# A change to a kernel

A Trainium2 kernel in Tile. Each change is traced through the code before it is run; then its result is given, and at the end why.

## The reference

~~~python
import jax, jax.numpy as jnp
from jax import lax
import numpy as np
D_MODEL = 1024
BATCH = 1
SEQ = 1024
DEPTH = 1
N_HEADS = 8
HEAD_DIM = 64
ATTN_WIDTH = N_HEADS * HEAD_DIM
IDX_HEADS = 8
IDX_DIM = 64
TOPK_MAX = 256
Q_BLOCK = 64
POOL_WIDTH = D_MODEL - ATTN_WIDTH
POOL_WINDOWS = (2, 4, 8, 16)
N_POOL_GROUPS = len(POOL_WINDOWS)
POOL_GROUP_DIM = POOL_WIDTH // N_POOL_GROUPS
D_FF = -(-8 * D_MODEL // (3 * 256)) * 256
ROPE_THETA = 10000.0
LN_EPS = 1e-5
ALPHA = (2.0 * DEPTH) ** 0.25
BETA = (8.0 * DEPTH) ** -0.25
N_MOD = 6
IN_SPLITS = (ATTN_WIDTH, ATTN_WIDTH, ATTN_WIDTH, POOL_WIDTH,
             IDX_HEADS * IDX_DIM, IDX_DIM, IDX_HEADS)
W_IN_COLS = sum(IN_SPLITS)
kernel_name = "hymba_dsa_pool_deepnorm_adaln"
def layer_norm(x, g, b):
    xf = x.astype(jnp.float32)
    mu = jnp.mean(xf, axis=-1, keepdims=True)
    var = jnp.mean(jnp.square(xf - mu), axis=-1, keepdims=True)
    y = (xf - mu) * lax.rsqrt(var + LN_EPS)
    return (y * g.astype(jnp.float32) + b.astype(jnp.float32)).astype(x.dtype)
def rope(x, pos):
    d = x.shape[-1]
    inv_freq = ROPE_THETA ** (-jnp.arange(0, d, 2, dtype=jnp.float32) / d)
    ang = pos[:, None] * inv_freq[None, :]
    cos = jnp.cos(ang)[None, :, None, :]
    sin = jnp.sin(ang)[None, :, None, :]
    xf = x.astype(jnp.float32)
    x1, x2 = jnp.split(xf, 2, axis=-1)
    out = jnp.concatenate([x1 * cos - x2 * sin, x2 * cos + x1 * sin], axis=-1)
    return out.astype(x.dtype)
def dsa_sparse_attention(q, k, v, iq, ik, iw):
    B, S = q.shape[0], q.shape[1]
    k_sel = min(TOPK_MAX, S // 4)
    nblk = S // Q_BLOCK
    pos_k = jnp.arange(S)
    ik_f = ik.astype(jnp.float32)
    def to_blocks(a):
        return a.reshape((B, nblk, Q_BLOCK) + a.shape[2:]).swapaxes(0, 1)
    def one_block(args):
        qb, iqb, iwb, t0 = args
        pos_q = t0 + jnp.arange(Q_BLOCK)
        causal = pos_k[None, :] <= pos_q[:, None]
        logits = jnp.einsum('bqhd,bsd->bqhs', iqb.astype(jnp.float32), ik_f) * (IDX_DIM ** -0.5)
        w = iwb.astype(jnp.float32) * (IDX_HEADS ** -0.5)
        score = jnp.einsum('bqh,bqhs->bqs', w, jax.nn.relu(logits))
        score = jnp.where(causal[None], score, -jnp.inf)
        _, idx = lax.top_k(score, k_sel)
        kg = jax.vmap(lambda kb, ib: kb[ib])(k, idx)
        vg = jax.vmap(lambda vb, ib: vb[ib])(v, idx)
        valid = idx <= pos_q[None, :, None]
        s = jnp.einsum('bqhd,bqkhd->bhqk', qb.astype(jnp.float32),
                       kg.astype(jnp.float32)) * (HEAD_DIM ** -0.5)
        s = jnp.where(valid[:, None], s, -jnp.inf)
        p = jax.nn.softmax(s, axis=-1)
        o = jnp.einsum('bhqk,bqkhd->bqhd', p, vg.astype(jnp.float32))
        return o.astype(q.dtype)
    starts = jnp.arange(nblk, dtype=jnp.int32) * Q_BLOCK
    out = lax.map(one_block, (to_blocks(q), to_blocks(iq), to_blocks(iw), starts))
    return out.swapaxes(0, 1).reshape(B, S, N_HEADS * HEAD_DIM)
def causal_multiscale_pool(u):
    B, S = u.shape[0], u.shape[1]
    ug = u.reshape(B, S, N_POOL_GROUPS, POOL_GROUP_DIM).astype(jnp.float32)
    cs = jnp.concatenate([jnp.zeros((B, 1, N_POOL_GROUPS, POOL_GROUP_DIM), jnp.float32),
                          jnp.cumsum(ug, axis=1)], axis=1)
    t = jnp.arange(S)
    outs = []
    for g, win in enumerate(POOL_WINDOWS):
        start = jnp.maximum(t + 1 - win, 0)
        sums = cs[:, t + 1, g] - cs[:, start, g]
        cnt = (t + 1 - start).astype(jnp.float32)
        outs.append(sums / cnt[None, :, None])
    pooled = jnp.stack(outs, axis=2)
    return (pooled - ug).astype(u.dtype)
def hybrid_mixer(h, w_in, w_pool, pool_scale, w_o):
    B, S = h.shape[0], h.shape[1]
    proj = h @ w_in
    offs = list(np.cumsum(IN_SPLITS)[:-1])
    q, k, v, u, iq, ik, iw = jnp.split(proj, offs, axis=-1)
    pos = jnp.arange(S, dtype=jnp.float32)
    q = rope(q.reshape(B, S, N_HEADS, HEAD_DIM), pos)
    k = rope(k.reshape(B, S, N_HEADS, HEAD_DIM), pos)
    v = v.reshape(B, S, N_HEADS, HEAD_DIM)
    iq = rope(iq.reshape(B, S, IDX_HEADS, IDX_DIM), pos)
    ik = rope(ik[:, :, None, :], pos)[:, :, 0, :]
    attn = dsa_sparse_attention(q, k, v, iq, ik, iw)
    pooled = causal_multiscale_pool(u)
    pool_out = jnp.einsum('bsgc,gcd->bsgd', pooled, w_pool).reshape(B, S, POOL_WIDTH) * pool_scale
    return jnp.concatenate([attn, pool_out], axis=-1) @ w_o
def swiglu(h, w_gate, w_up, w_down):
    return (jax.nn.silu(h @ w_gate) * (h @ w_up)) @ w_down
def setup_inputs(seed: int = 0) -> dict:
    key = jax.random.key(seed)
    ks = jax.random.split(key, 16)
    f32 = jnp.float32
    x = jax.random.normal(ks[0], (BATCH, SEQ, D_MODEL), f32)
    c = jax.random.normal(ks[1], (BATCH, D_MODEL), f32)
    w_mod = jax.random.normal(ks[2], (DEPTH, D_MODEL, N_MOD * D_MODEL), f32) * (0.5 * D_MODEL ** -0.5)
    b_mod = 0.02 * jax.random.normal(ks[3], (DEPTH, N_MOD * D_MODEL), f32)
    col_scale = np.concatenate([
        np.full(ATTN_WIDTH, 1.0), np.full(ATTN_WIDTH, 1.0),
        np.full(ATTN_WIDTH, BETA), np.full(POOL_WIDTH, BETA),
        np.full(IDX_HEADS * IDX_DIM, 1.0), np.full(IDX_DIM, 1.0), np.full(IDX_HEADS, 1.0)
    ]).astype(np.float32) * (D_MODEL ** -0.5)
    w_in = jax.random.normal(ks[4], (DEPTH, D_MODEL, W_IN_COLS), f32) * jnp.asarray(col_scale)
    w_pool = jax.random.normal(ks[5], (DEPTH, N_POOL_GROUPS, POOL_GROUP_DIM, POOL_GROUP_DIM), f32) * (POOL_GROUP_DIM ** -0.5)
    pool_scale = 1.0 + 0.1 * jax.random.normal(ks[6], (DEPTH, POOL_WIDTH), f32)
    w_o = jax.random.normal(ks[7], (DEPTH, D_MODEL, D_MODEL), f32) * (BETA * D_MODEL ** -0.5)
    ln1_g = 1.0 + 0.02 * jax.random.normal(ks[8], (DEPTH, D_MODEL), f32)
    ln1_b = 0.02 * jax.random.normal(ks[9], (DEPTH, D_MODEL), f32)
    w_gate = jax.random.normal(ks[10], (DEPTH, D_MODEL, D_FF), f32) * (D_MODEL ** -0.5)
    w_up = jax.random.normal(ks[11], (DEPTH, D_MODEL, D_FF), f32) * (BETA * D_MODEL ** -0.5)
    w_down = jax.random.normal(ks[12], (DEPTH, D_FF, D_MODEL), f32) * (BETA * D_FF ** -0.5)
    ln2_g = 1.0 + 0.02 * jax.random.normal(ks[13], (DEPTH, D_MODEL), f32)
    ln2_b = 0.02 * jax.random.normal(ks[14], (DEPTH, D_MODEL), f32)
    return {"x": x, "c": c, "w_mod": w_mod, "b_mod": b_mod, "w_in": w_in,
            "w_pool": w_pool, "pool_scale": pool_scale, "w_o": w_o,
            "ln1_g": ln1_g, "ln1_b": ln1_b, "w_gate": w_gate, "w_up": w_up,
            "w_down": w_down, "ln2_g": ln2_g, "ln2_b": ln2_b}
def reference(x, c, w_mod, b_mod, w_in, w_pool, pool_scale, w_o,
              ln1_g, ln1_b, w_gate, w_up, w_down, ln2_g, ln2_b):
    for l in range(DEPTH):
        mod = jax.nn.silu(c) @ w_mod[l] + b_mod[l]
        shift1, scale1, gate1, shift2, scale2, gate2 = [m[:, None, :] for m in jnp.split(mod, N_MOD, axis=-1)]
        h = x * (1.0 + scale1) + shift1
        mix = hybrid_mixer(h, w_in[l], w_pool[l], pool_scale[l], w_o[l])
        x = layer_norm(ALPHA * x + gate1 * mix, ln1_g[l], ln1_b[l])
        h = x * (1.0 + scale2) + shift2
        ffn = swiglu(h, w_gate[l], w_up[l], w_down[l])
        x = layer_norm(ALPHA * x + gate2 * ffn, ln2_g[l], ln2_b[l])
    return x
_drawn_inputs = setup_inputs
def setup_inputs(seed=0):
    import zlib
    import numpy as np
    out = dict(_drawn_inputs(seed))
    spreads = {}
    factors = {'b_mod': 8.0,
     'pool_scale': 8.0,
     'ln1_g': 8.841,
     'ln1_b': 8.357,
     'ln2_g': 7.54,
     'ln2_b': 7.87}
    for name, (base, spread) in spreads.items():
        noise = np.random.default_rng([zlib.crc32(name.encode()), seed]).standard_normal(out[name].shape)
        drawn = base * np.exp(spread * noise) if base else spread * noise
        out[name] = __import__('jax').numpy.asarray(drawn.astype(out[name].dtype))
    for name, factor in factors.items():
        out[name] = (out[name] * factor).astype(out[name].dtype)
    return out
~~~

## The kernel

This version passes the check below. Parts that the changes do not touch are left out, as marked.

~~~python
import math
from contextlib import ExitStack
import numpy as np
import concourse.bass as bass
import concourse.tile as tile
from concourse import mybir
from concourse.masks import make_identity
from concourse._compat import with_exitstack
F32 = mybir.dt.float32
F32R = mybir.dt.float32r
I32 = mybir.dt.int32
I16 = mybir.dt.int16
U16 = mybir.dt.uint16
BF16 = mybir.dt.bfloat16
AF = mybir.ActivationFunctionType
ALU = mybir.AluOpType
P = 128
S = 1024
D = 1024
NT = S // P
KT = D // P
NH = 8
HD = 64
TOPK = 256
FF = 2816
NFP = FF // P // 2
ALPHA = 2.0 ** 0.25
LN_EPS = 1e-5
WINDOWS = (2, 4, 8, 16)
BIG = 1.0e30
NEG = -3.0e38
NOT_TAKEN = -(2.0 ** 100)
TILES_A = [[4, 3], [2]]
TILES_V = [7, 6, 5]
PIN = "VAG"
W_POOL = (1, 3)
AHEAD = 2
AHEAD_SMALL = 2
NORM = 2
NORM_SMALL = 2
STEP_ORDER = "SPNT"
COPY_N = 4
COPY_V = (0,)
START_A = 5
MODS = (8, 2)
Q_AT = ((1, 0), (2, 0))
WARM = 66
SLACK = {"V": 0.3, "A": 0.4}
SYNC = 0.06
UPDATE = "G"
POOL_AT = 3
LEAD = 4
REGION_G = ((1, 2, 4, 5, 6), (1, 2, 4, 5, 6), (1, 2, 4, 6), (1, 2, 4, 6))
ACT_G = ("A11", "A22", "S2", "S3")
SUM_G = ("S2", "S3", "S4")
DOWN_AT = "gdgdgdggdgdgdd"
AFF_G = (7, 5, 3, 1)
LAST_V = 2
MID = ((3, 0), (3, 0.5), (3, 1), (2, 0), (2, 0.5), (2, 1), (1, 0), (0, 0))
def f_(ap):
    return ap.bitcast(F32)
class Times:
    GRAIN = 64
    def __init__(self):
        self.sbuf = [np.zeros(4096), np.full(4096, " "), np.zeros(4096), np.full(4096, " ")]
        self.psum, self.prev = {}, {}
        self.dma = 0.0
        self.fill = None
    def place(self, ap):
        if ap.name in self.prev or ap.name in self.psum:
            p = self.psum.setdefault(ap.name, [np.zeros(2), np.full(2, " "), np.zeros(2), np.full(2, " ")])
            o = ap.offset % 1024
            return p, slice(o // 512, (o + ap.shape[-1] - 1) // 512 + 1) if len(ap.shape) == 2 else slice(0, 2)
        rng = getattr(ap.tensor, "manual_sbuf_range", None)
# ... lines 75 to 87 left out
    def ready(self, q, outs, ins):
        t = 0.0
        for aps, kinds in ((outs, (0, 2)), (ins, (0,))):
            for ap in aps:
                if (p := self.place(ap)) is not None:
                    for k in kinds:
                        t = max(t, (p[0][k][p[1]] + SYNC * (p[0][k + 1][p[1]] != q)).max())
                    old = self.prev.get(ap.name)
                    if k == 2 and old in self.psum:
                        t = max(t, self.psum[old][2].max() + SYNC)
        return t
    def done(self, q, outs, ins, t):
        for aps, k in ((ins, 2), (outs, 0)):
            for ap in aps:
                if (p := self.place(ap)) is not None:
                    p[0][k][p[1]] = np.maximum(p[0][k][p[1]], t) if k else t
                    p[0][k + 1][p[1]] = q
class Queue:
    def __init__(self, tc, eng, name, pinned, times):
        self.tc, self.eng, self.name, self.pinned, self.times, self.t = tc, eng, name, pinned, times, 0.0
    def cost(self, op, out, k):
        n = 1
        for s_ in out.shape[1:]:
            n *= s_
        if self.name == "T":
            return 0.107 if op == "transpose" else max(n, 60) / 2400
        if self.name == "A":
            return max(0.19, 0.05 + n * 0.00088) + (0.09 if "accum_out" in k else 0)
        if self.name == "G":
            return 0.12 + n * {"tensor_tensor": 0.00225, "scalar_tensor_tensor": 0.0014}.get(op, 0.00125)
        if out.dtype in (BF16, I16, U16) and op in ("tensor_scalar", "tensor_tensor", "tensor_copy"):
            return 0.07 + n * (0.00065 if "accum_out" in k or op == "tensor_tensor" else 0.0003)
        return 0.07 + n * (0.00053 if op == "tensor_scalar" else 0.00106)
    def __getattr__(self, op):
        f = getattr(self.eng, op)
        def call(*a, **k):
# ... lines 124 to 135 left out
            if aps:
                at = max(self.t, tm.ready(self.name, outs, ins))
                self.t = at + self.cost(op, aps[0], k)
                tm.done(self.name, outs, ins, self.t)
            if self.name in self.pinned:
                self.tc.keep_in_program_order(ins_)
            return ins_
# ... lines 143 to 150 left out
):
    nc = tc.nc
    pinned, times = set(), Times()
    V, A, G, T, SP = (Queue(tc, e, n, pinned, times) for e, n in
                      ((nc.vector, "V"), (nc.scalar, "A"), (nc.gpsimd, "G"), (nc.tensor, "T"), (nc.sync, "S")))
    area, at = {}, (nc.sbuf_base + 31) // 32 * 32
    for nm_, words in (("H", 16384), ("K", 8192), ("V", 8192), ("W", 8192), ("X", 8640), ("C", 1280),
                       ("R", 3072), ("G", 1024), ("T", 2048)):
        area[nm_] = at
        at += 4 * words
    nc.alloc_sbuf_tensor("arena", [P, (at - nc.sbuf_base) // 4], F32)
    ps2 = ctx.enter_context(tc.tile_pool(name="ps2", bufs=2, space=bass.MemoryType.PSUM))
    ps1 = ctx.enter_context(tc.tile_pool(name="ps1", bufs=4, space=bass.MemoryType.PSUM))
    def buf(where, off, n, name, dt=F32):
        return nc.alloc_sbuf_tensor_at(f"{name}_{where}{off}", [P, n], dt, offset=area[where] + 4 * off).ap()
    n_ps = [0]
    ps_ring = {"ps1": [], "ps2": []}
    def ps_tile(pool, tag, n, depth, nm):
        n_ps[0] += 1
        t = pool.tile([P, n], F32, tag=tag, name=f"{nm}_{n_ps[0]}")
        ring = ps_ring[tag]
        times.prev[t[:, 0:n].name] = ring[-depth] if len(ring) >= depth else None
        ring.append(t[:, 0:n].name)
        return t
    def psA(nm="pa"):
        return ps_tile(ps1, "ps1", 512, 4, nm)
    def psB(nm="pb"):
        return ps_tile(ps2, "ps2", 1024, 2, nm)
    hT = [buf("H", k * 2048, 2048, "hT", F32R) for k in range(KT)]
    WS = [buf("W", k * 2048, 2048, "ws", F32R) for k in range(4)]
    RAW = [buf("R", i * 1024, 1024, "raw") for i in range(3)]
    GR = buf("G", 0, 1024, "gr")
    XS = buf("X", 0, 4224, "score")
    C = buf("C", 0, 768, "const")
    co = [0]
    def const(n):
        a = C[:, co[0] : co[0] + n]
        co[0] += n
        assert co[0] <= 768
        return a
# ... lines 191 to 210 left out
    def raw_slot():
        n_raw[0] += 1
        return RAW[(n_raw[0] - 1) % 3]
    def split(dst, raw, n, lo_eng=None):
        A.activation(dst[:, 0:n], raw, AF.Copy)
        (lo_eng or V).tensor_tensor(dst[:, n : 2 * n], raw, f_(dst[:, 0:n]), ALU.subtract)
    def load_w(dst, src, lo_eng=None):
        raw = raw_slot()
        SP.dma_start(raw, src)
        split(dst, raw, 1024, lo_eng)
    def hh(k, lo, t0, n):
        b = 1024 if lo else 0
        return hT[k][:, b + t0 : b + t0 + n]
    def ww(k, lo, c0, n):
        b = (1024 if lo else 0) + (k % 2) * 512
        return WS[k // 2][:, b + c0 : b + c0 + n]
    SPLITS = ((0, 0), (0, 1), (1, 0))
    def mm_k(ps, lhs, rhs, ks):
        for k in ks:
            for m, (a, b) in enumerate(SPLITS):
                T.matmul(ps, lhs(k, a), rhs(k, b), start=(k == 0 and m == 0), stop=(k == KT - 1 and m == 2))
# ... lines 232 to 250 left out
    def wikk(k, lo):
        b = (576 if lo else 0) + k * 72
        return wik[:, b : b + 72]
    def dot(wm, col):
        V.tensor_tensor_reduce(wm, wm, srow, 1.0, 0.0, ALU.mult, ALU.add, col)
# ... lines 256 to 291 left out
    V.tensor_tensor(silc, silc, ccol, ALU.mult)
    def rope(eng, dst, tmp, src, cosv, sinv):
        sv = src.rearrange("p n (two d) -> p n two d", two=2)
        tv = tmp.rearrange("p n (two d) -> p n two d", two=2)
        s4 = sinv.rearrange("p n (two d) -> p n two d", two=2)
        eng.tensor_tensor(tv, sv[:, :, ::-1, :], s4, ALU.mult)
        eng.tensor_tensor(dst, src, cosv, ALU.mult)
        eng.tensor_tensor(dst, dst, tmp, ALU.add)
    def bc(ap, n):
        return ap.unsqueeze(1).to_broadcast([P, n, 64])
    v3 = lambda ap: ap.rearrange("p (n d) -> p n d", d=64)
    def rope_tok(eng, raw, tmp, t):
        rope(eng, v3(raw), v3(tmp), v3(raw), bc(csv[:, t, 0, :], 8), bc(csv[:, t, 1, :], 8))
# ... lines 305 to 312 left out
    def rope_pool(t, pp):
        raw = rbr[:, (n_rb[0] % 3) * 512 : (n_rb[0] % 3) * 512 + 512]
        n_rb[0] += 1
        A.activation(raw, pp, AF.Copy)
        rope_tok(G, raw, ptmp, t)
        return raw
    def proj_pieces(t, w0=0):
        pp = psA("pj")
        def piece(k0):
            return lambda: mm_k(pp, lambda k, a: hh(k, a, t * P, P), lambda k, b: ww(k, b, 0, 512), [k0, k0 + 1])
        return pp, [piece(k0) for k0 in range(0, KT, 2)]
    q_spill = []
    raws = {}
    def q_evac(t, pp):
        q_spill.append((t, rope_pool(t, pp)))
    def q_flush(keep):
        while len(q_spill) > keep:
            t, raw = q_spill.pop(0)
            SP.dma_start(q_d[t], raw)
    def iq_take(i):
        A.activation(iqraw[:, (i - 2) * 512 : (i - 1) * 512], psq[i], AF.Copy)
    def iq_raw(i):
        return iqraw[:, (i - 2) * 512 : (i - 1) * 512]
# ... lines 336 to 338 left out
    MRING = [buf("T", 0, 1024, "modraw"), buf("T", 1024, 1024, "modraw"), buf("X", 6528, 1024, "modraw"),
             buf("V", 7168, 1024, "modraw")]
    n_m = [0]
    def mring():
        n_m[0] += 1
        return MRING[n_m[0] % 4]
    def gate_acc(row, acc, ring, ahead):
        slots = []
        def load(k):
            if k < KT:
                wm = ring()
                SP.dma_start(wm, wmg_in[row, k])
                slots.append(wm)
# ... lines 352 to 361 left out
    def kept(op, *a):
        own = "V" not in pinned
        pinned.add("V")
        getattr(V, op)(*a)
        if own:
            pinned.discard("V")
# ... lines 368 to 372 left out
        def load(u):
            if u < 16:
                SP.dma_start(ring[u % 3], wmc_in[u // 8, u % 8])
# ... lines 376 to 449 left out
    rrr = buf("K", 4096, 4096, "relu")
    def q_transpose(src):
        pt = psA("qT")
        for pr in range(4):
            T.transpose(pt[:, pr * P : (pr + 1) * P], src[:, pr * P : (pr + 1) * P], ident)
        return pt
    def q_operands(pt, qa, ql):
        pv = pt.rearrange("p (r t) -> p r t", t=P)
        qv = qa.rearrange("p (r e t) -> p r e t", e=2, t=P)
        A.activation(qv[0:64, :, 0, :], pv[0:64], AF.Copy)
        A.activation(qv[64:128, :, 1, :], pv[64:128], AF.Copy)
        A.activation(qv[64:128, :, 0, :], pv[0:64], AF.Copy)
        A.activation(qv[0:64, :, 1, :], pv[64:128], AF.Copy)
        lv = ql.rearrange("p (r t) -> p r t", t=P)
        V.tensor_tensor(lv[0:64], pv[0:64], f_(qv[0:64, :, 0, :]), ALU.subtract)
        V.tensor_tensor(lv[64:128], pv[64:128], f_(qv[64:128, :, 1, :]), ALU.subtract)
    def chunks(n):
        return [(c, min(512, n - c)) for c in range(0, n, 512)]
    def scores_pair(ps_e, ps_o, qa, ql, pr, kE, kO, n):
        for ps_, e, ks in ((ps_e, 0, kE), (ps_o, 1, kO)):
            for c0, w in chunks(n):
                T.matmul(ps_[:, c0 : c0 + w], qa[:, (2 * pr + e) * P : (2 * pr + e + 1) * P], ks[:, c0 : c0 + w],
                         start=True, stop=False)
        for c0, w in chunks(n):
            for ps_, e, ks in ((ps_e, 0, kE), (ps_o, 1, kO)):
                rows = slice(64 * e, 64 * e + 64)
                T.matmul(ps_[:, c0 : c0 + w], ql[rows, pr * P : (pr + 1) * P], ks[rows, c0 : c0 + w],
                         start=False, stop=True)
# ... lines 478 to 487 left out
    def iq_ops(i):
        return qa2[:, (i % 2) * 1024 : (i % 2) * 1024 + 1024], ql2[:, (i % 2) * 512 : (i % 2) * 512 + 512]
# ... lines 490 to 498 left out
    def score(i):
        return XS[:, s_off[i] : s_off[i] + P * (i + 1)]
# ... lines 501 to 504 left out
    def junkd(i):
        return junks.get(i, junk7)[:, 0 : P * (i + 1)]
# ... lines 507 to 515 left out
    def bisect(tiles, cols, on_act):
# ... lines 517 to 522 left out
        def trash(i):
            return (ja if on_act else junkd(i))[:, 0 : P * (i + 1)]
# ... lines 525 to 542 left out
        sum_w = sum(w_(i) for i in tiles)
        def search_v(bits, base, low):
            V.memset(cand, float(1 << (bits - 1)))
            for b in range(bits - 1, -1, -1):
                yield "V", 0.35 + 0.72 * sum_w
                for m, i in enumerate(tiles):
                    dt = U16 if low else I16
                    V.tensor_scalar(trash(i).bitcast(dt), kv[i].bitcast(dt), one(cand, m), one(base, m),
                                    ALU.is_ge, ALU.add, accum_out=one(cntc, m))
                V.tensor_scalar(pr, cntc, 0.0, float(1 << b), ALU.is_ge, ALU.mult)
                off = -float(1 << (b - 1)) if b > 0 else -1.0
                V.scalar_tensor_tensor(cand, pr, off, cand, ALU.add, ALU.add)
        def search_a(bits, low):
            V.memset(cand, 0.5 - float(1 << (bits - 1)))
            for b in range(bits - 1, -1, -1):
# ... lines 558 to 610 left out
    def open_stream(*a):
        pinned.update(PIN)
        b = bisect(*a)
        streams.append([T.t, next(b), b])
        times.fill = fill
    def start(st):
        return max(st[0], queues[st[1][0]].t)
    def advance(st):
        fill, times.fill = times.fill, None
        q = queues[st[1][0]]
        try:
            st[1] = next(st[2])
        except StopIteration:
            streams.remove(st)
        st[0] = q.t
        times.fill = fill
    def need(i):
        while i not in biased:
            advance(min(streams, key=start))
    def fill(q, until):
        while True:
            todo = [st for st in streams if (st[1][0] == q.name and start(st) + st[1][1] <= until + SLACK.get(q.name, 0.0))
                    or (st[1][0] == "G" and start(st) < until)]
            if not todo:
                return
            advance(min(todo, key=start))
    n_rr = [0]
    qt = [1, None, []]
    def q_piece():
        if not qt[2]:
            if qt[0] >= NT:
                return
            qt[1], qt[2] = proj_pieces(qt[0])
        qt[2].pop(0)()
        if not qt[2]:
            qpend.append((qt[0], qt[1]))
            qt[0] += 1
# ... lines 648 to 677 left out
        G.affine_select(dg, dg, pattern=[[-1, P]], compare_op=ALU.is_ge, fill=NEG, base=0, channel_multiplier=1)
# ... lines 679 to 682 left out
    PADW = 1040
    ub = [buf("V", i * PADW, PADW, "ub") for i in range(3)] + [buf("V", 7152, PADW, "ub")]
    phi, plo = buf("V", 3120, 1024, "phi", F32R), buf("V", 4144, 1024, "plo", F32R)
    KR = buf("K", 0, 8192, "kr", F32R)
    VF = [buf("V", q * 2048, 2048, "vf") for q in range(2)]
    kst = KR.rearrange("p (h s) -> p h s", s=S)
    vst = [v.rearrange("p (t h d) -> p t h d", h=NH, d=HD) for v in VF]
    def u_mm(g, c):
        pp = psA("u")
        mm_k(pp, lambda k, b: ww(k, b, g * P, P), lambda k, a: hh(k, a, c * 512, 512), range(KT))
        return pp
# ... lines 694 to 707 left out
    def u_split(g):
        cur, own = u_cur[g]
        V.scalar_tensor_tensor(cur[:, 16:PADW], cur[:, 16:PADW], 1.0 / WINDOWS[g], own[:, 16:PADW], ALU.mult, ALU.subtract)
        A.activation(phi, cur[:, 16:PADW], AF.Copy)
    def u_split2(g):
        cur, own = u_cur[g]
        V.tensor_tensor(plo, cur[:, 16:PADW], f_(phi), ALU.subtract)
    pouts = [buf("K", q * 1024, 1024, "pout") for q in range(2)]
    def u_pool(g):
        pout = pouts[g % 2]
        po = [psA("po"), psA("po")]
        for c in range(2):
            c0 = slice(c * 512, (c + 1) * 512)
            for n_, (wl, xs) in enumerate(((0, phi), (512, phi), (0, plo))):
                T.matmul(po[c], wps[:, wl + g * P : wl + (g + 1) * P], xs[:, c0], start=n_ == 0, stop=n_ == 2)
        for c in range(2):
            A.activation(pout[:, c * 512 : (c + 1) * 512], po[c], AF.Copy, scale=pscale[:, g : g + 1])
        SP.dma_start(pool_d[g], pout)
    def k_transpose(t, raw):
        pt = psA("kT")
        for pr in range(4):
            T.transpose(pt[:, pr * P : (pr + 1) * P], raw[:, pr * P : (pr + 1) * P], ident)
        pv = pt.rearrange("p (r t) -> p r t", t=P)
        kv = kst[:, :, t * P : (t + 1) * P].rearrange("p (r e) t -> p r e t", e=2)
        A.activation(kv[0:64, :, 0, :], pv[0:64], AF.Copy)
        A.activation(kv[64:128, :, 1, :], pv[64:128], AF.Copy)
        V.tensor_tensor(kv[64:128, :, 0, :], pv[0:64], f_(kv[0:64, :, 0, :]), ALU.subtract)
        V.tensor_tensor(kv[0:64, :, 1, :], pv[64:128], f_(kv[64:128, :, 1, :]), ALU.subtract)
    def v_take(t, pp):
        A.activation(vst[t // 4][:, t % 4], v3(pp), AF.Copy)
    def gate_fin(dst, acc, row, base):
        SP.dma_start(base, bg_in[row : row + 1, :].to_broadcast([P, 1024]))
        for c in range(2):
            pm = psA("gt")
            cc = slice(c * 512, (c + 1) * 512)
            T.matmul(pm, ones, acc[:, cc], start=True, stop=True)
            V.tensor_tensor(dst[:, cc], base[:, cc], pm, ALU.add)
    def w_loads(w_in):
        for kp in range(3):
            raws[kp] = raw_slot()
            SP.dma_start(raws[kp], w_in[kp])
        raws[3] = w_in
    def w_split(kp):
        split(WS[kp], raws[kp], 1024, G if kp in W_POOL else V)
        if kp == 0:
            raws[3], w_in = raw_slot(), raws[3]
            SP.dma_start(raws[3], w_in[3])
    late = {}
    def at_(slot, f):
        late.setdefault(slot, []).append(f)
# ... lines 758 to 771 left out
    def u_f(g, c):
        return lambda pp, ks: mm_k(pp, lambda k, b: ww(k, b, g * P, P), lambda k, a: hh(k, a, c * 512, 512), ks)
    def t_f(t):
        return lambda pp, ks: mm_k(pp, lambda k, a: hh(k, a, t * P, P), lambda k, b: ww(k, b, 0, 512), ks)
    def take(t, pp, slot):
        raw = rope_pool(t, pp)
        at_(slot, lambda: k_transpose(t, raw))
    groups = [("u", g, c) for g in (3, 2, 1, 0) for c in range(2)] + [("k", t, 0) for t in range(NT)] + [("v", t, 0) for t in range(NT)]
    PAIRS = (0, 6, 8, 14, 16)
    held, pair = {}, None
    for n_, (kind, a, b) in enumerate(groups):
# ... lines 783 to 819 left out
    def stat_cols(n):
        o = n_st[0]
        n_st[0] = (o + n) % 128 if o + n + n <= 128 else 0
        return stat[0][:, o : o + n]
# ... lines 824 to 830 left out
    def q_load(i):
        raw = raw_slot()[:, 0:512]
        SP.dma_start(raw, q_d[i])
        return raw
    def q_make(i, raw, pt=None):
        b = qab[i]
        qops[i] = (b[:, 0:1024], b[:, 1024:1536])
        q_operands(pt if pt is not None else q_transpose(raw), *qops[i])
    for s_ in (last, last + 1):
# ... lines 840 to 847 left out
    def cat_slot(g):
        return WS[g]
# ... lines 850 to 852 left out
    def u_scores(u):
        g, pr, i = u
        n = P * (i + 1)
        qa, ql = qops[i]
        if n <= 512:
            both = psB("s")
            pse, pso = both[:, 0:512], both[:, 512:1024]
        else:
            pse, pso = psB("s"), psB("s")
        scores_pair(pse, pso, qa, ql, pr, kst[:, 2 * pr, :], kst[:, 2 * pr + 1, :], n)
        live[u] = [pse, pso]
# ... lines 864 to 880 left out
    def u_norm(u):
        o_, sums = live[u]
        V.reciprocal(sums, sums)
        for sm, su in o_:
            G.tensor_scalar(sm, sm, su, 0.0, ALU.mult, ALU.add)
# ... lines 886 to 902 left out
    def pair_pv(g, pr):
        po = psA("o")
        J = 2 * g + 1
        for m, j in enumerate([0] + [J] + list(range(1, J))):
            q0 = P if j == J else 0
            for e in (0, 1):
                T.matmul(po[64 * e : 64 * e + 64, q0:256], vst[j // 4][:, j % 4, 2 * pr + e], ptb[pr % 2][e][:, j, q0:256],
                         start=(m == 0), stop=(m == J))
        return po
    def pair_cat(g, pr, po):
        ca = cat_slot(g)
        A.activation(ca[:, pr * 256 : (pr + 1) * 256], po[:, 0:256], AF.Copy)
        V.tensor_tensor(ca[:, 1024 + pr * 256 : 1024 + (pr + 1) * 256], po[:, 0:256], f_(ca[:, pr * 256 : (pr + 1) * 256]), ALU.subtract)
    HR = buf("H", 0, 28672, "hr", F32R)
    WO = [buf("V", 4096 + q * 2048, 2048, "wo", F32R) for q in (0, 1)] + [HR[:, 16384 + q * 2048 : 16384 + (q + 1) * 2048] for q in range(6)]
    wo_raw = {}
    def wo_load(k):
        wo_raw[k] = raw_slot()
        SP.dma_start(wo_raw[k], wo_in[k])
        G.tensor_tensor(wo_raw[k], wo_raw[k], GR, ALU.mult)
    def wo_split(k):
        split(WO[k], wo_raw[k], 1024)
    PLT = HR[:, 10240:16384].rearrange("p (g a q t) -> p g a q t", a=2, q=4, t=256)
    PLT0 = buf("T", 0, 2048, "plT", F32R).rearrange("p (a q t) -> p a q t", a=2, q=4)
    pl_raw = {}
    def pool_load(q):
        pl_raw[q] = raw_slot()
        SP.dma_start(pl_raw[q], pool_d[q])
    def pool_split(q):
        r = pl_raw[q].rearrange("p (g t) -> p g t", t=256)
        for hi, lo, src in ((PLT0[:, 0, q], PLT0[:, 1, q], r[:, 0]),
                            (PLT[:, ::-1, 0, q], PLT[:, ::-1, 1, q], r[:, 1:4])):
            A.activation(hi, src, AF.Copy)
            V.tensor_tensor(lo, src, f_(hi), ALU.subtract)
# ... lines 937 to 942 left out
    for n_, u in enumerate(units):
        g, pr, i = u
        for step in STEP_ORDER:
            if step == "S":
                while nxt < nu and nxt <= n_ + (AHEAD if units[nxt][0] > 1 else AHEAD_SMALL):
                    u_scores(units[nxt])
                    u_exp(units[nxt])
                    nxt += 1
            elif step == "P" and i % 2 == 1 and n_ > 0:
                pair_cat(*units[n_ - 1][0:2], pair_pv(*units[n_ - 1][0:2]))
            elif step == "N":
                while nrm < nu and nrm <= n_ + (NORM if units[nrm][0] > 1 else NORM_SMALL):
                    u_norm(units[nrm])
                    nrm += 1
# ... lines 957 to 960 left out
        if n_ >= MODS[0]:
            for _ in range(MODS[1]):
                next(mod_steps, None)
        if g > 0 and (pr, i % 2) in Q_AT:
            t = 2 * (g - 1) + 1 - Q_AT.index((pr, i % 2))
            q_make(t, q_load(t))
        if g == 0 and n_ == nu - 7:
            wo_load(0)
        if g == 0 and n_ == nu - 5:
            wo_split(0)
            wo_load(1)
            wo_load(2)
    while streams:
        advance(streams[0])
    times.fill = None
# ... lines 976 to 987 left out
    XR = [buf("X", t * 1024, 1024, "res") for t in range(NT)]
    ORDER = [7, 6, 5, 4, 3, 2, 1, 0]
    for t in ORDER:
        SP.dma_start(XR[t], x_in[t * P : (t + 1) * P, :])
    def cat_op(k, lo, t):
        g, q0 = t // 2, (t % 2) * P
        if k < 4:
            b = lo * 1024 + k * 256 + q0
            return cat_slot(g)[:, b : b + P]
        return (PLT[:, 3 - g] if g else PLT0)[:, lo, k - 4, q0 : q0 + P]
# ... lines 998 to 1024 left out
    def wo_mm(pp, t, k, c):
        for m, (a, b) in enumerate(SPLITS):
            T.matmul(pp, cat_op(k, a, t), WO[k][:, b * 1024 + c * 512 : b * 1024 + (c + 1) * 512],
                     start=(k == 0 and m == 0), stop=(k == KT - 1 and m == 2))
    def wo_evac(t, c, pp):
        z = XR[t][:, c * 512 : (c + 1) * 512]
        V.scalar_tensor_tensor(z, z, float(np.float32(ALPHA)), pp, ALU.mult, ALU.add)
    B11, T3, T2, B21, T1, T4, B22 = range(7)
    TOK = HR.rearrange("p (i b w) -> p i b w", b=7, w=1024)
    STAGE = [buf("W", g * 2048, 2048, "stage") for g in range(4)]
    def staged(i, b):
        s_, q = (0 if b in (B11, B21, B22, 7) else 1), {B11: 0, B21: 1, B22: 2, 7: 3, T1: 0, T2: 1, T3: 2, T4: 3}[b]
        return STAGE[(1 if i == 3 else 3) - s_][:, q * 512 : (q + 1) * 512]
    def region_t(t):
        z, i = XR[t], (7 - t) // 2
        for c in range(2):
# ... lines 1041 to 1044 left out
            for k in range(4):
                kk = 4 * c + k
                s_, b_ = h2c[:, kk : kk + 1], h2c[:, 8 + kk : 9 + kk]
                dst = q[:, k * P : (k + 1) * P]
                if c == 0 and t < 2:
                    V.tensor_scalar(dst, pt[:, k * P : (k + 1) * P], s_, b_, ALU.mult, ALU.add)
                else:
                    A.activation(dst, pt[:, k * P : (k + 1) * P], AF.Identity, bias=b_, scale=s_)
    def region_sums(i):
        f = lambda b: staged(i, b)
        q12 = f(7)
        V.tensor_tensor(f(T1), q12, f(B11), ALU.subtract)
        G.tensor_tensor(f(T3), f(B22), q12, ALU.subtract)
        V.tensor_tensor(f(T2), f(B22), f(T1), ALU.subtract)
        V.tensor_tensor(f(T4), f(B21), f(T2), ALU.subtract)
    def region_split(i):
        f = lambda b: staged(i, b)
        for b in (B11, T3, T2, B21, T1, T4, B22):
            A.activation(TOK[:, i, b, 0:512], f(b), AF.Copy)
            (G if b in REGION_G[i] else V).tensor_tensor(TOK[:, i, b, 512:1024], f(b), f_(TOK[:, i, b, 0:512]), ALU.subtract)
    RING = [buf("V", 6144, 1024, "wblk", F32R), buf("V", 7168, 1024, "wblk", F32R)]
    RING += [buf("T", q * 1024, 1024, "wblk", F32R) for q in range(2)]
    NRING = len(RING)
    FIRST = [buf("R", 2048, 1024, "wblk", F32R)] + RING + [buf("W", 6144 + q * 1024, 1024, "wblk", F32R) for q in range(2)]
    SETS = [buf("R", 0, 2048, "wraw"), buf("W", 0, 2048, "wraw")]
    ACTS = {"A11": buf("W", 4096, 1024, "act", F32R), "S4": buf("W", 5120, 1024, "act", F32R),
            "A12": buf("W", 2048, 1024, "act", F32R), "A22": buf("W", 3072, 1024, "act", F32R),
            "S1": buf("R", 2048, 1024, "act", F32R),
            "S2": buf("W", 6144, 1024, "act", F32R), "S3": buf("W", 7168, 1024, "act", F32R)}
    PLAIN = [ACTS[a_] for a_ in ("A11", "S1", "A12", "A22")]
    GTMP = [buf("V", 4096 + q * 512, 512, "gtmp") for q in range(4)]
    UTMP = [buf("X", 8192 + q * 512, 512, "utmp") for q in range(3)]
    STEPS = (("A11", B11), ("S3", T3), ("S2", T2), ("A12", B21), ("S1", T1), ("S4", B22), ("A22", T4))
    DOWN = (("A11", "B11", True, (22,)), ("A12", "B21", False, (11,)), ("S1", "T1", True, (22,)), ("A22", "T4", False, (-21,)),
            ("S3", "T3", True, (22,)), ("S4", "B22", False, (-12,)), ("S2", "T2", True, (22,)))
    loads, blocks = [], []
    for p in range(NFP):
        sets = {}
        for kind in ("g", "d", "u"):
            if kind == "d" and not 1 <= p < NFP - 1:
                continue
            n_set = sets[kind] = len(loads)
            loads.append((kind, p - 1 if kind == "d" else p))
        names = {"g": [s_[0] for s_ in STEPS], "d": [d_[1] for d_ in DOWN], "u": [s_[0] for s_ in STEPS]}
        for kind in (DOWN_AT if "d" in sets else "g" * 7) + "u" * 7:
            w_ = names[kind].pop(0)
            blocks.append((sets[kind], w_, not names[kind]))
    for p in (NFP - 2, NFP - 1):
        blocks += [(len(loads), (fi, c), fi * c == 1) for c in (0, 1) for fi in (0, 1)]
        loads.append(("d", p))
    pos = {"made": 0, "used": 0}
    def block(n):
        if n < 7:
            return FIRST[n]
        if n < len(blocks) - 8 or n >= len(blocks) - 4:
            return RING[(n - 7) % NRING]
        return TOK[:, 1, n + 8 - len(blocks)]
    def raw_set(n):
        return SETS[(n + 1) % 2 if n else 0]
    def load_set(n):
        if n < len(loads):
            kind, p = loads[n]
            SP.dma_start(raw_set(n), {"g": wg_in, "u": wup_in, "d": wd_in}[kind][p])
    def make_block():
        if pos["made"] == len(blocks):
            return
        n_set, w_, end = blocks[pos["made"]]
        dst = block(pos["made"])
        pos["made"] += 1
        r = raw_set(n_set)
        a11, a12, a21, a22 = (r[:, q * 512 : (q + 1) * 512] for q in range(4))
        if loads[n_set][0] == "d":
            gated = lambda x, c: G.tensor_tensor(x, x, GR[:, c * 512 : (c + 1) * 512], ALU.mult)
            if type(w_) is tuple:
                fi, c = w_
                src = r[:, fi * 1024 + c * 512 : fi * 1024 + (c + 1) * 512]
                gated(src, c)
            else:
                src = {"B11": a11, "B21": a21, "T1": a11, "T4": a21, "T3": a12, "B22": a22, "T2": a11}[w_]
                if w_ in ("B11", "B21"):
                    gated(src, 0)
                elif w_ == "T1":
                    gated(a12, 1)
                    G.tensor_tensor(a11, a12, a11, ALU.subtract)
                elif w_ == "T4":
                    gated(a22, 1)
                    G.tensor_tensor(a11, a22, a11, ALU.subtract)
                    G.tensor_tensor(a21, a11, a21, ALU.subtract)
                elif w_ == "T3":
                    G.tensor_tensor(a12, a22, a12, ALU.subtract)
        else:
            src = {"A11": a11, "S3": a11, "S2": a11, "A12": a12, "S1": a21, "A22": a22, "S4": a12}[w_]
            if w_ == "S3":
                G.tensor_tensor(a11, a11, a21, ALU.subtract)
            elif w_ == "S2":
                G.tensor_tensor(a11, a22, a11, ALU.subtract)
            elif w_ == "S1":
                G.tensor_tensor(a21, a21, a22, ALU.add)
            elif w_ == "S4":
                G.tensor_tensor(a12, a12, a11, ALU.subtract)
        split(dst, src, 512, G if loads[n_set][0] == "d" and type(w_) is str else V)
        if end and n_set:
            load_set(n_set + 2)
    def use_blocks(n):
        pos["used"] += n
        lead = LEAD + 4 if pos["used"] >= len(blocks) - 11 else LEAD
        while pos["made"] < min(pos["used"] + lead, len(blocks)):
            make_block()
    def act_split(dst, s, j, eng):
        A.activation(dst[:, j], s[:, j], AF.Copy)
        eng.tensor_tensor(dst[:, 512 + j.start : 512 + j.stop], s[:, j], f_(dst[:, j]), ALU.subtract)
    gu_bank, gu_blk = {}, {}
    def gu_step(kind, n, i0, ni, act):
        gu_blk[n] = pos["used"] + (n if i0 + ni < 4 else n == 4)
        j = slice(i0 * P, (i0 + ni) * P)
        if n in (0, 1, 3):
            gu_bank["ADxB"[n]] = psA("gu")[:, 0 : ni * P]
        ps_ = gu_bank["ADABAAD"[n]]
        def mm(out_, m_, ks, new):
            w_, b = block(gu_blk[m_]), STEPS[m_][1]
            pv = out_.rearrange("p (i q) -> p i q", q=P)
            for k in ks:
                for m, (x, y) in enumerate(SPLITS):
                    T.matmul(pv, w_[:, x * 512 + k * P : x * 512 + (k + 1) * P], TOK[:, i0 : i0 + ni, b, y * 512 + k * P : y * 512 + (k + 1) * P],
                             start=(new and k == 0 and m == 0), stop=(k == 3 and m == 2), skip_group_check=True)
        t1, t2, t4 = (x[:, j] for x in ((GTMP[0], GTMP[1], GTMP[3]) if kind == "g" else UTMP))
        def out(q, val):
            s_ = GTMP[(0, 2, 1, 3)[q]]
            if kind == "g":
                A.activation(s_[:, j], val, AF.Silu)
                return
            V.tensor_tensor(s_[:, j], s_[:, j], val, ALU.mult)
            if type(act) is list:
                act_split(act[q], s_, j, V if q == 2 else G)
                return
            g11, g12, g21, g22 = GTMP
            if q != 1:
                nm_ = {0: "A11", 2: "A12", 3: "A22"}[q]
                act_split(act[nm_], s_, j, G if nm_ in ACT_G else V)
            for nm_, dst, x, y, op in {1: (("S1", UTMP[0], g21, g22, ALU.add), ("S3", UTMP[2], g11, g21, ALU.subtract),
                                           ("S2", g11, UTMP[0], g11, ALU.subtract)),
                                       2: (("S4", g12, g11, g12, ALU.subtract),)}.get(q, ()):
                (G if nm_ in SUM_G else V).tensor_tensor(dst, x, y, op)
                act_split(act[nm_], dst, j, G if nm_ in ACT_G else V)
        mm(ps_, n, range(2 if n == 3 else 4), n in (0, 1, 3))
        if n in (0, 2, 4):
            A.activation((t1, None, t2, None, t4)[n], ps_, AF.Copy)
        if n == 4:
            mm(gu_bank["B"], 3, (2, 3), False)
            V.tensor_tensor(t4, t4, gu_bank["D"], ALU.add)
            out(3, t4)
            V.tensor_tensor(t1, t1, gu_bank["B"], ALU.add)
            out(0, t1)
        elif n == 5:
            out(1, ps_)
        elif n == 6:
            V.tensor_tensor(t2, t2, ps_, ALU.add)
            out(2, t2)
        if i0 + ni == 4:
            use_blocks((1, 1, 1, 0, 2, 1, 1)[n])
    def gate_up(kind, act, after=None):
        for n in range(7):
            gu_step(kind, n, 0, 4, act)
            if after is not None:
                after(n)
    def act_op(q, lo, t):
        o = lo * 512 + (7 - t) // 2 * P
        return q[t % 2][:, o : o + P]
    first = {}
    pw = psB("wo")
    first[(7, 0)], first[(7, 1)] = pw[:, 0:512], pw[:, 512:1024]
    pw = psB("wo")
    first[(6, 0)], first[(6, 1)] = pw[:, 0:512], pw[:, 512:1024]
    first[(5, 0)], first[(5, 1)] = psA("wo"), psA("wo")
    for k in range(KT):
        for t in (7, 6, 5):
            for c in range(2):
                wo_mm(first[(t, c)], t, k, c)
# ... lines 1223 to 1227 left out
    SP.dma_start(GR, ln_in[0:1, 0:1024].to_broadcast([P, 1024]))
    mid = [lambda: region_t(7), lambda: region_t(6), lambda: (region_sums(0), region_split(0)), lambda: region_t(5), lambda: region_t(4),
           lambda: (region_sums(1), region_split(1)), lambda: region_t(3), lambda: (region_t(2), region_sums(2))]
    mid = dict(zip(MID, mid))
    for t in (4, 3, 2, 1, 0):
        if t == 4:
            ps_ = psA("wo"), psA("wo")
        else:
            pw = psB("wo")
            ps_ = pw[:, 0:512], pw[:, 512:1024]
        for c in range(2):
            for k in range(KT):
                wo_mm(ps_[c], t, k, c)
            for at in ((t, c), (t, c + 0.5)):
                if at in mid:
                    mid[at]()
        for c in range(2):
            wo_evac(t, c, ps_[c])
        layer_norm_tile(XR[t])
        if t == 2:
# ... lines 1248 to 1258 left out
    for n in range(7):
        gu_step("g", n, 0, 2, None)
        if n == 1:
            region_t(1)
# ... lines 1263 to 1267 left out
    def E(rc, i):
        t = 7 - 2 * i if rc >= 20 else 6 - 2 * i
        return XR[t][:, 0:512] if rc % 10 == 1 else XR[t][:, 512:1024]
    todo = list(ORDER)
    def affine(n=0):
        if todo:
            t = todo.pop(0)
            V.tensor_tensor(XR[t], XR[t], GR, ALU.mult)
            (G if t in AFF_G else V).tensor_tensor(XR[t], XR[t], lnb, ALU.add)
            if t % 2 == 0:
                for to in (12, 21):
                    G.tensor_tensor(E(to, (7 - t) // 2), E(to, (7 - t) // 2), E(22, (7 - t) // 2), ALU.subtract)
            if not todo:
                SP.dma_start(GR, g2_d.to_broadcast([P, 1024]))
    for n in range(7):
        gu_step("g", n, 2, 2, None)
        if n in (1, 3, 5, 6):
            affine()
    gate_up("u", ACTS, lambda n: affine())
    bank = {}
    def down_step(p, n):
        a_, w_, new, (to,) = DOWN[n]
        wd_ = block(pos["used"])
        if new:
            pb = [psB("dn"), psB("dn")]
            bank.update({i: pb[i // 2][:, (i % 2) * 512 : (i % 2 + 1) * 512] for i in range(4)})
        for i in range(4):
            for m, (a, b) in enumerate(SPLITS):
                T.matmul(bank[i], ACTS[a_][:, a * 512 + i * P : a * 512 + (i + 1) * P], wd_[:, b * 512 : (b + 1) * 512],
                         start=(new and m == 0), stop=(m == 2), skip_group_check=True)
            z = E(abs(to), i)
            op = ALU.add if to > 0 else ALU.subtract
            if p == 0 and (n == 0 or not new):
                V.scalar_tensor_tensor(z, z, float(np.float32(ALPHA)), bank[i], ALU.mult, op)
            else:
                V.tensor_tensor(z, z, bank[i], op)
        use_blocks(1)
    for p in range(1, NFP - 1):
        n_g = n_d = 0
        for kind in DOWN_AT:
            if kind == "g":
                gu_step("g", n_g, 0, 4, None)
                n_g += 1
            else:
                down_step(p - 1, n_d)
                n_d += 1
        gate_up("u", ACTS if p < NFP - 2 else PLAIN)
    for i in range(4):
        for to in (12, 21):
            G.tensor_tensor(E(to, i), E(to, i), E(22, i), ALU.add)
    gate_up("g", None)
    acts = PLAIN + [TOK[:, 0, q] for q in range(4)]
    gate_up("u", acts[4:8])
    while pos["made"] < len(blocks):
        make_block()
    lnb2 = raw_set(len(loads) - 2)
    SP.dma_start(lnb2, ln_in[1:2, :].to_broadcast([P, 2048]))
    for t in ORDER:
        parts = (0, 512, 1024) if t != ORDER[-1] else (0, 512, 768, 1024)
        for c0, c1 in zip(parts, parts[1:]):
            c, n = c0 // 512, c1 - c0
            pp = psA("dn")[:, 0:n]
            for q in range(4):
                wd_ = block(pos["used"] + 4 * (q // 2) + 2 * c + q % 2)
                for m, (a, b) in enumerate(SPLITS):
                    T.matmul(pp, act_op(acts[2 * q : 2 * q + 2], a, t), wd_[:, b * 512 + c0 % 512 : b * 512 + c0 % 512 + n],
                             start=(q == 0 and m == 0), stop=(q == 3 and m == 2))
            z = XR[t][:, c0:c1]
            V.tensor_tensor(z, z, pp, ALU.add)
        z, g_, b_ = XR[t], lnb2[:, 0:1024], lnb2[:, 1024:2048]
        cols = [(0, 1024)]
        if t in ORDER[0:-LAST_V]:
# ... lines 1340 to 1348 left out
def host_layout(inputs):
# ... lines 1350 to 1355 left out
    win = a["w_in"][0]
    pos = np.arange(S, dtype=np.float32)
    ex = (-np.arange(0, HD, 2, dtype=np.float32) / np.float32(HD)).astype(np.float64)
    inv = (10000.0 ** ex).astype(np.float32)
    ang = (pos[:, None] * inv[None, :]).astype(np.float64)
    cos, sin = np.cos(ang).astype(np.float32), np.sin(ang).astype(np.float32)
    cs = np.concatenate([cos, cos, -sin, sin], axis=1)
    cnt = np.ones((4, 16), np.float32)
    for g, w in enumerate(WINDOWS):
        for t in range(16):
            cnt[g, t] = np.float32(w) / np.float32(min(t + 1, w))
    gu = lambda w: f(w.reshape(8, P, NFP, 2, P).transpose(2, 1, 3, 0, 4).reshape(NFP, P, 2048))
    pair = lambda w: f(w.reshape(4, 2, P, 512).transpose(0, 2, 1, 3).reshape(4, P, 1024))
    return {
        "x": f(x),
# ... lines 1371 to 1392 left out
        "wup": gu(a["w_up"][0]),
        "wd": f(a["w_down"][0].reshape(NFP, 2, P, 1024).transpose(0, 2, 1, 3).reshape(NFP, P, 2048)),
    }
_INS = ["x", "xT", "c", "cs", "cnt", "crow", "wma", "wmc", "wmg", "bcol", "bg", "wiq", "wikw", "wu", "wq", "wk", "wv",
        "wpool", "pscale", "wo", "lncol", "ln", "wg", "wup", "wd"]
def kernel(**inputs):
# ... lines 1399 to 1401 left out
    from concourse.bass_utils import run_bass_kernel_spmd as _run
    nc = _bacc.Bacc("TRN2", target_bir_lowering=False, num_devices=1, dynamic_dma_scratch_size=1024)
    host = host_layout(inputs)
    arrays, args = {}, []
    for name in _INS:
        a = host[name]
        arrays[f"in_{name}_dram"] = a
        args.append(nc.dram_tensor(f"in_{name}_dram", a.shape, _mybir.dt.from_np(a.dtype), kind="ExternalInput").ap())
    args.append(nc.dram_tensor("out_0_dram", (S, D), _mybir.dt.float32, kind="ExternalOutput").ap())
# ... lines 1411 to 1415 left out
~~~

## The check

Each version is built for the chip and then run in the instruction-level simulator with its race detector on. The run must end, and the outputs must be finite and agree with the reference within bounds. A version can fail by a data race, a semaphore race, a deadlock, NaN or inf, wrong values, a read of memory that it has not written, or a refusal by the build. The simulator fills memory that was never written with NaN and refuses most reads of bytes that still belong to an earlier tile. Tile gives a tile its slot at its first write; tiles of one tag take their slots in the order in which the code first writes them, while other ready work may be reordered; a deadlock over slots is found when the kernel is built. The race detector takes semaphore waits and drains, with what follows from them, as order. Queue order serves between TensorE's matmuls and transposes, except in the row-tile case below; on another engine it does not order a compute instruction's write after an earlier compute instruction's read, whatever the distance. It also counts as data races, when nothing orders them, two engines on one PSUM bank and 32-partition quadrant, reads included; two matmuls from different row tiles of one tiling mode into one bank and quadrant; and two Pool instructions in which different Q7 cores both read or both write the same 16 partitions, the cores being counted from each operand's start partition. A wait on an engine's compute instruction covers its earlier compute instructions. Most reads of SBUF or PSUM bytes last written under another tensor's name are refused, padding included.

## Change 1, to the kernel above

~~~diff
--- before.py
+++ after.py
@@ -51,9 +51,9 @@
 POOL_AT = 3
 LEAD = 4
 REGION_G = ((1, 2, 4, 5, 6), (1, 2, 4, 5, 6), (1, 2, 4, 6), (1, 2, 4, 6))
-ACT_G = ("A11", "A22", "S2", "S3")
+ACT_G = ("S2", "S3", "S4")
 SUM_G = ("S2", "S3", "S4")
-DOWN_AT = "gdgdgdggdgdgdd"
+DOWN_AT = "ggdgdgdgdgdgduduuuuuu"
 AFF_G = (7, 5, 3, 1)
 LAST_V = 2
 MID = ((3, 0), (3, 0.5), (3, 1), (2, 0), (2, 0.5), (2, 1), (1, 0), (0, 0))
@@ -1086,7 +1086,7 @@
             n_set = sets[kind] = len(loads)
             loads.append((kind, p - 1 if kind == "d" else p))
         names = {"g": [s_[0] for s_ in STEPS], "d": [d_[1] for d_ in DOWN], "u": [s_[0] for s_ in STEPS]}
-        for kind in (DOWN_AT if "d" in sets else "g" * 7) + "u" * 7:
+        for kind in DOWN_AT if "d" in sets else "g" * 7 + "u" * 7:
             w_ = names[kind].pop(0)
             blocks.append((sets[kind], w_, not names[kind]))
     for p in (NFP - 2, NFP - 1):
@@ -1154,8 +1154,8 @@
         A.activation(dst[:, j], s[:, j], AF.Copy)
         eng.tensor_tensor(dst[:, 512 + j.start : 512 + j.stop], s[:, j], f_(dst[:, j]), ALU.subtract)
     gu_bank, gu_blk = {}, {}
-    def gu_step(kind, n, i0, ni, act):
-        gu_blk[n] = pos["used"] + (n if i0 + ni < 4 else n == 4)
+    def gu_step(kind, n, i0, ni, act, halves=True):
+        gu_blk[n] = pos["used"] + (n if i0 + ni < 4 else n == 4 and halves)
         j = slice(i0 * P, (i0 + ni) * P)
         if n in (0, 1, 3):
             gu_bank["ADxB"[n]] = psA("gu")[:, 0 : ni * P]
@@ -1175,22 +1175,28 @@
                 return
             V.tensor_tensor(s_[:, j], s_[:, j], val, ALU.mult)
             if type(act) is list:
-                act_split(act[q], s_, j, V if q == 2 else G)
+                act_split(act[q], s_, j, V)
                 return
             g11, g12, g21, g22 = GTMP
+            def act_hi(nm_, src):
+                A.activation(act[nm_][:, j], src[:, j], AF.Copy)
+                return lambda: (G if nm_ in ACT_G else V).tensor_tensor(
+                    act[nm_][:, 512 + j.start : 512 + j.stop], src[:, j], f_(act[nm_][:, j]), ALU.subtract)
             if q != 1:
-                nm_ = {0: "A11", 2: "A12", 3: "A22"}[q]
-                act_split(act[nm_], s_, j, G if nm_ in ACT_G else V)
+                low.append(act_hi({0: "A11", 2: "A12", 3: "A22"}[q], s_))
+            if q == 2:
+                low.pop()()
             for nm_, dst, x, y, op in {1: (("S1", UTMP[0], g21, g22, ALU.add), ("S3", UTMP[2], g11, g21, ALU.subtract),
                                            ("S2", g11, UTMP[0], g11, ALU.subtract)),
                                        2: (("S4", g12, g11, g12, ALU.subtract),)}.get(q, ()):
                 (G if nm_ in SUM_G else V).tensor_tensor(dst, x, y, op)
-                act_split(act[nm_], dst, j, G if nm_ in ACT_G else V)
-        mm(ps_, n, range(2 if n == 3 else 4), n in (0, 1, 3))
+                low.append(act_hi(nm_, dst))
+        mm(ps_, n, range(2 if n == 3 and halves else 4), n in (0, 1, 3))
         if n in (0, 2, 4):
             A.activation((t1, None, t2, None, t4)[n], ps_, AF.Copy)
         if n == 4:
-            mm(gu_bank["B"], 3, (2, 3), False)
+            if halves:
+                mm(gu_bank["B"], 3, (2, 3), False)
             V.tensor_tensor(t4, t4, gu_bank["D"], ALU.add)
             out(3, t4)
             V.tensor_tensor(t1, t1, gu_bank["B"], ALU.add)
@@ -1201,7 +1207,10 @@
             V.tensor_tensor(t2, t2, ps_, ALU.add)
             out(2, t2)
         if i0 + ni == 4:
-            use_blocks((1, 1, 1, 0, 2, 1, 1)[n])
+            use_blocks((1, 1, 1, 0, 2, 1, 1)[n] if halves else 1)
+        while low:
+            low.pop(0)()
+    low = []
     def gate_up(kind, act, after=None):
         for n in range(7):
             gu_step(kind, n, 0, 4, act)
@@ -1302,22 +1311,23 @@
             else:
                 V.tensor_tensor(z, z, bank[i], op)
         use_blocks(1)
+    pinned.update("TVAG")
     for p in range(1, NFP - 1):
-        n_g = n_d = 0
+        n_of = {"g": 0, "d": 0, "u": 0}
         for kind in DOWN_AT:
-            if kind == "g":
-                gu_step("g", n_g, 0, 4, None)
-                n_g += 1
+            n = n_of[kind]
+            n_of[kind] += 1
+            if kind == "d":
+                down_step(p - 1, n)
             else:
-                down_step(p - 1, n_d)
-                n_d += 1
-        gate_up("u", ACTS if p < NFP - 2 else PLAIN)
+                gu_step(kind, n, 0, 4, None if kind == "g" else ACTS if p < NFP - 2 else PLAIN, kind == "u")
     for i in range(4):
         for to in (12, 21):
             G.tensor_tensor(E(to, i), E(to, i), E(22, i), ALU.add)
     gate_up("g", None)
     acts = PLAIN + [TOK[:, 0, q] for q in range(4)]
     gate_up("u", acts[4:8])
+    pinned.clear()
     while pos["made"] < len(blocks):
         make_block()
     lnb2 = raw_set(len(loads) - 2)
~~~

### Trace

1. Hunks in order.
 - `ACT_G` moves A11 and A22 low halves from G to V, and S4 from V to G.
 - `DOWN_AT` now has 21 letters and covers the up steps too; the block list uses it directly.
 - `gu_step` gains `halves`, which alters `gu_blk`, the k range of step 3, the second part of bank B and the `use_blocks` count.
 - `out` splits each activation into a high copy now and a low subtract queued in `low`; plain lists always use V.
 - The p loop is one loop over the string. Pinning "TVAG" surrounds it and the last two gate_ups.

2. Does the string hold seven of each kind? `ggdgdgdgdgdgduduuuuuu` has g at 1,2,4,6,8,10,12; d at 3,5,7,9,11,13,15; u at 14,16..21. That is 7, 7 and 7. `names[kind].pop(0)` never meets an empty list, and `n_of` ends at 7 each. The conditional groups as `DOWN_AT if "d" in sets else ("g"*7 + "u"*7)`, so p=0 and p=10 keep 14 blocks. `len(blocks)` is unchanged.

3. Do block numbers in use match those made? In the loop at p=1, `used` starts at 14.
 - g0 takes 14, g1 takes 15, d0 takes `block(pos["used"])` = 16, g2 17, d1 18.
 - g3 with `halves` False reads all of k 0..3 from 19 and advances by 1. d2 reads 20. g4 has `n == 4 and halves` = False, so it reads 21.
 - Later, g5 is 23, g6 is 25, d5 is 26, u0 is 27, d6 is 28, u1 is 29 and u2 is 30.
 - u3 has `halves` True: it reads 31 and advances 0. u4 reads used+1 = 32, then block 31 again through `gu_blk[3]`, and advances 2.
 
 Nothing lies between u3 and u4, so no down step sees the stalled counter. Each p consumes 21. The made list has the same letter order, so kinds match.

4. Is a ring slot overwritten before its reader in code order? `make_block` runs while made < used + 4, and the slot is `(n - 7) % 4`. Block n replaces n-4, which is below `used`; at u3 the counter stays put, which protects 31 until u4 has read it. `use_blocks` comes after both `mm` calls. Closed.

5. Raw sets: a u block is now made before the last d block. For p=1 the sets are g=2, d=3, u=4, with slots 1, 0, 1.
 - The last g block ends set 2 and calls `load_set(4)` before any u block; d set 3 lives in slot 0 and is untouched by block u A11.
 - d's end loads 5 into slot 0. u's end loads 6 into slot 1.
 - At p=9 the sets are 26, 27, 28; d's end loads 29 and u's end loads 30. At p=10, g29 loads 31 and u30 loads 32.
 
 No load precedes the last block of its slot's former owner. In-place combinations such as T4's on a21 touch only d's set, and their order inside the kind is unchanged.

6. GR: could the first d block multiply by gamma instead of gate2? `affine` has four calls in the second half of g and four after u0..u3; the eighth issues `SP.dma_start(GR, g2_d...)`. After u2 used is 10 and made is 14. u3 advances nothing, and u4 makes up to 16. The first d block is 16, made after u5. The GR load is earlier in code. Closed.

7. Do up steps overwrite activations that down steps still need? u0 sits before d6. Step 0 writes only bank A and UTMP[0]; `out` is first called at n == 4, after d6 in code. Steps g0..g6 write only GTMP, while d reads ACTS and XR. So d6's S2 operand is still the one of p-1. For p=9, `PLAIN` is likewise written only from u4 on.

8. The deferred lows are the new reads most open to stale data.
 - n=4: A22 from GTMP[3] and A11 from GTMP[0] are queued; both drain at step end, before n=5 turns g11 into S2.
 - n=5: S1 comes from UTMP[0], S3 from UTMP[2], S2 from g11. S2's sum reads UTMP[0] and writes g11, neither of which spoils the S1 or S3 sources. Three lows then run.
 - n=6: the A12 low reads g12, and S4 would overwrite g12. The code has `if q == 2: low.pop()()` before the sums. `low` was empty on entry, so the pop takes exactly A12's. S4's low drains at the end.
 
 `act_hi` receives `nm_` and `src` as parameters, so the loop variable is not captured late; `j` belongs to the call that drains. `low = []` is bound before the first `gu_step` call. The high copy that each low reads is issued first. All operands are SBUF fp32 or f32r views, legal on V and on G.

9. Bank arithmetic with `halves` False. B is a fresh psA tile at n=3: start at k=0, m=0, all four k, stop at k=3. V reads it at n=4 in `t1 + B`. D is written in step 1 with its start flag, read at n=4, and added to at n=6. A is copied at 0, 2 and 4 between accumulations and read at 5 after the last. The sum has the same terms as before. Each psA tile is a whole bank and psB spans two, so the interleaved d groups cannot clear g's written bits.

10. Slots under pinned queues: can T in program order starve? ps1 has four slots; g holds A, D, B; u0 comes after g6, whose read ends D. At most three are live. ps2 has two; each new pair at d0, d2, d4, d6 follows the V reads of the previous pair in code. Every slot awaited is released by earlier instructions, so code order itself is a valid schedule. A, V and G pinned in the same order add only forward edges. `__getattr__` is partly left out, and how the builder treats pinned T is not visible.

11. Conflicts on PSUM between engines: A copies of bank A against T's next accumulation, or V's reads of D against step 6, are ordinary dependencies on tiles. No hand-made wait is removed. G touches no PSUM in the moved work: both act subtract operands are SBUF. Pool operands all start at partition 0, so Q7 cores keep their own partitions.

12. The tail: `gate_up("g", None)` and `gate_up("u", acts[4:8])` use the default `halves=True`. Wider lead starts once used reaches len-11, which happens at u4 (len-10). Remaining steps read TOK slots 6 and 5 while TOK[:, 1, 0..3] is filled. This is unaffected. `act_split(act[q], s_, j, V)` reads s_ before anything rewrites it. `pinned.clear()` then frees the scheduler, and data dependencies remain.

13. Weighing: no count, slot or value disagrees. The riskiest new access is the deferred A12 low read of g12, closed by `low.pop()()` ahead of the S4 sum; next is d6 after u0, closed by ACTS being written only from n=4. What remains is unseen builder behaviour with T pinned. The forecast is that the version should pass.

Verdict before the run: it passes the check (chance of passing: 88 in 100).

### Result

The version passed the check.

## Why change 1 passed

A near version gave wrong values:

~~~text
output 0 (1, 1024, 1024): relative error 4.591e-01 (under 2e-2 is asked for); farthest at (0, 883, 148): -29.21221160888672 for 40.3587760925293
~~~

From that version to this one:

~~~diff
--- before.py
+++ after.py
@@ -1179,16 +1179,17 @@
                 return
             g11, g12, g21, g22 = GTMP
-            todo_ = []
+            def act_hi(nm_, src):
+                A.activation(act[nm_][:, j], src[:, j], AF.Copy)
+                return lambda: (G if nm_ in ACT_G else V).tensor_tensor(
+                    act[nm_][:, 512 + j.start : 512 + j.stop], src[:, j], f_(act[nm_][:, j]), ALU.subtract)
             if q != 1:
-                todo_.append(({0: "A11", 2: "A12", 3: "A22"}[q], s_))
+                low.append(act_hi({0: "A11", 2: "A12", 3: "A22"}[q], s_))
+            if q == 2:
+                low.pop()()
             for nm_, dst, x, y, op in {1: (("S1", UTMP[0], g21, g22, ALU.add), ("S3", UTMP[2], g11, g21, ALU.subtract),
                                            ("S2", g11, UTMP[0], g11, ALU.subtract)),
                                        2: (("S4", g12, g11, g12, ALU.subtract),)}.get(q, ()):
                 (G if nm_ in SUM_G else V).tensor_tensor(dst, x, y, op)
-                todo_.append((nm_, dst))
-            for nm_, src in todo_:
-                A.activation(act[nm_][:, j], src[:, j], AF.Copy)
-                low.append(lambda nm_=nm_, src=src: (G if nm_ in ACT_G else V).tensor_tensor(
-                    act[nm_][:, 512 + j.start : 512 + j.stop], src[:, j], f_(act[nm_][:, j]), ALU.subtract))
+                low.append(act_hi(nm_, dst))
         mm(ps_, n, range(2 if n == 3 and halves else 4), n in (0, 1, 3))
         if n in (0, 2, 4):
~~~

The near version issues the high copy and the low subtract of A12 only after the S4 sum, and that sum overwrites their source. For q == 2, `s_` is `GTMP[1]`, which is `g12`, and S4 is computed in place by `("S4", g12, g11, g12, ALU.subtract)`. A12's high copy and low subtract must both read `g12` before that. In the passing version `act_hi` issues the high copy at once, and `if q == 2: low.pop()()` issues the subtract ahead of the S4 sum. `low` is empty on entry to n=6, so the pop takes A12's entry.

The near version only appended A12 to `todo_`, ran the S4 sum, and then made both copies. Both halves of A12 therefore came from the S4 value in every p that fills `ACTS`. Down step A12 multiplied the wrong activation, all finite. The message shows only relative error 4.591e-01 and a farthest point of -29.2 for 40.4. It names no line, but the differing lines leave no other change of data. The other deferred sources survive: A22 in `g22`, A11 in `g11`, S1 in `UTMP[0]`, S3 in `UTMP[2]`, S2 in `g11` and S4 in `g12` are not rewritten before the step drains `low`.

The rule comes from the code: dependencies follow issue order, so a read issued after an in-place write gets the new value. Chip behaviour: not run.

The trace in hindsight. The forecast was right. Step 8 decided it: it named `g12` as the overwritten source and the early pop as the guard. Step 13 ranked that same access as the riskiest.

Step 4 is false where it says "Block n replaces n-4": blocks 7 to 10 take the ring slots that `FIRST` gave to blocks 1 to 4, so they replace n-6. From block 11 on it is n-4, except at the tail: the four blocks from len-8 go to `TOK`, so the last four blocks replace n-8 in the ring. All of these lie below `used` when the new block is made.

The other counts recompute: 21 letters, seven of each kind, d0 at block 16, u4 reaching used = len-10. The pass settles that the build accepts T in program order here.

To carry over. When a read of a buffer is deferred past later statements, list every in-place update of that buffer up to the point where the deferred call runs. Here both the high copy and the low subtract of `g12` had to precede the S4 sum.
